# A change to a kernel

A Trainium2 kernel in raw Bass. Each change is traced through the code before it is run; then its result is given, and at the end why.

## The inputs

From the reference program:

~~~python
D_MODEL = 1024
BATCH = 1
SEQ = 512
DEPTH = 2
DEC_BATCH = 1
DEC_SEQ = 32
PAST_LEN = 512
CHUNK = 64
EPS = 1e-6
N_AB = (DEPTH + 1) // 2
N_C = DEPTH // 2
H_A = D_MODEL // 256
DK_A = 128
DV_A = 128
CONV_W = 4
A_QK = H_A * DK_A
A_V = H_A * DV_A
CONV_DIM = 2 * A_QK + A_V
H_B = D_MODEL // 256
HD_B = 128
B_W = H_B * HD_B
FOX_QBLK = 128
HQ_C = D_MODEL // 64
HKV_C = HQ_C // 4
G_C = HQ_C // HKV_C
HD_C = 64
WINDOW = 128
NB_C = WINDOW // CHUNK
H_X = 4
HD_X = 128
MEM_LEN = 256
D_FF = 4 * D_MODEL
AB_IN = CONV_DIM + A_V + 2 * H_A + 3 * B_W + H_B
AB_MIX = A_V + B_W
C_IN = (HQ_C + 2 * HKV_C) * HD_C
C_MIX = HQ_C * HD_C
kernel_name = 'hybrid_stream_gdn_fox_swa_step'
~~~

The reference program's inputs, by name, type and shape:

~~~text
x_prompt: float32 [1, 512, 1024]
mem_prompt: float32 [1, 256, 1024]
x_sample: float32 [1, 32, 1024]
state_gdn: float32 [1, 1, 4, 128, 128]
state_gdn_conv: float32 [1, 1, 3, 1536]
cache_fox_k: float32 [1, 1, 512, 4, 128]
cache_fox_v: float32 [1, 1, 512, 4, 128]
cache_fox_logf: float32 [1, 1, 512, 4]
cache_swa_k: float32 [1, 1, 128, 4, 64]
cache_swa_v: float32 [1, 1, 128, 4, 64]
cache_mem_k: float32 [2, 1, 256, 4, 128]
cache_mem_v: float32 [2, 1, 256, 4, 128]
g_mix: float32 [2, 1024]
w_in_ab: float32 [1, 1024, 3596]
conv_w_a: float32 [1, 4, 1536]
a_log_a: float32 [1, 4]
dt_bias_a: float32 [1, 4]
onorm_g_a: float32 [1, 128]
f_bias_b: float32 [1, 4]
w_out_ab: float32 [1, 1024, 1024]
w_in_c: float32 [1, 1024, 1536]
sinks_c: float32 [1, 16]
w_out_c: float32 [1, 1024, 1024]
g_mem: float32 [2, 1024]
w_xkv: float32 [2, 1024, 1024]
g_cross: float32 [2, 1024]
w_xq: float32 [2, 1024, 512]
w_xo: float32 [2, 512, 1024]
g_mlp: float32 [2, 1024]
w_up: float32 [2, 1024, 4096]
w_down: float32 [2, 4096, 1024]
g_final: float32 [1024]
~~~

## The kernel

This version passes the check below. Parts that the changes do not touch are left out, as marked.

~~~python
import concourse.bass as bass
from concourse import mybir
from contextlib import ExitStack
def build_program(nc, t):
    f32, f32r = mybir.dt.float32, mybir.dt.float32r
    ALU, ACT, AX = mybir.AluOpType, mybir.ActivationFunctionType, mybir.AxisListType
    D = t["x_prompt"].shape[2]
    NPT = t["x_prompt"].shape[1]
    NS = t["x_sample"].shape[1]
    N = NPT + NS
    HALF = N // 2
    KT = D // 128
    H = t["state_gdn"].shape[2]
# ... lines 14 to 24 left out
    TT = NPT // 128
# ... lines 26 to 57 left out
    with ctx:
# ... lines 59 to 83 left out
        sq = place("sq", [128, 2, N])
# ... lines 85 to 110 left out
        rs = place("rs", [128, 3, 2])
# ... lines 112 to 182 left out
        kd = [place(f"kd{j}", [128, H, 128], at=xh_at + 4 * H * 128 * j) for j in range(TT)] + [
# ... lines 184 to 186 left out
        um = [place(f"um{j}", [128, H, 128], at=xl_at + 4 * H * 128 * j) for j in range(TT)] + [
# ... lines 188 to 195 left out
        S = delta_buf("S", [128, 4, H, 128])
# ... lines 197 to 199 left out
        o_rows = [ua[:, 2 * H:3 * H, 128 * j:128 * j + 128] for j in range(TT)] + [um[TT][:, :, :]]
        y_split = place("y_split", [128, 2 * H, UPAD], f32r, at=ARENA)
        head_ss = rs[:, 0:2, :].rearrange("p a b -> p (a b)")
# ... lines 203 to 245 left out
        def gain(norm, k):
            return column(NORM_ROW[norm] * KT + k)
# ... lines 248 to 273 left out
        rec_pe, rec_act, rec_dve = sem("rec_pe"), sem("rec_act"), sem("rec_dve")
# ... lines 275 to 296 left out
        norm_sq, norm_ln, norm_rs, norm_mul = sem("norm_sq"), sem("norm_ln"), sem("norm_rs"), sem("norm_mul")
# ... lines 298 to 318 left out
        def fox_units():
            out = []
            for h in range(H):
                hd = slice(h * HD, (h + 1) * HD)
                for j, a, P in TOK[:TT]:
                    o = (slice(None), H + h, slice(a, a + P))
                    out.append(unit(kind="fox", P=P, q=[qb_f[:, h, a:a + P]], keys=[[(kb_f[:, h, 0:a + P], a + P)]],
                                    bias=nF[:, h, :], PT=PT0,
                                    v=[(128, [vb_n[:, c, hd]]) for c in range(j + 1)], D=HD, hi=xh[o], lo=xl[o]))
            heads = [slice(h * HD, (h + 1) * HD) for h in range(H)]
            o = (slice(None), slice(H, 2 * H), slice(NPT, N))
            out.insert(2, unit(kind="fox", P=H * NS, stack=H, q=[qb_f[:, h, NPT:N] for h in range(H)],
                               keys=[[(kpT[:, h, :], PAST), (kb_f[:, h, NPT:N], NS)] for h in range(H)],
                               bias=nF_s[:, :], PT=PT0,
                               v=[(128, [vp_n[:, c, hd] for hd in heads]) for c in range(PAST // 128)] + [
                                   (NS, [vb_n[0:NS, TT, hd] for hd in heads])], D=HD, hi=xh[o], lo=xl[o]))
            return out
        def cross_units():
            out = []
            for h in range(0, H, 2):
                for j, a, P in TOK[:TT]:
                    vv = [(128, [kv_n[:, c, (H + g) * HD:(H + g + 1) * HD] for g in (h, h + 1)])
                          for c in range(MEM // 128)]
                    o = (slice(None), slice(H + h, H + h + 2), slice(a, a + P))
                    out.append(unit(kind="cross", h=h, P=P, q=[q_x[:, g, a:a + P] for g in (h, h + 1)],
                                    keys=[[(kvT[:, g, :], MEM)] for g in (h, h + 1)], scale=1.0,
                                    PT=PTX, v=vv, D=HD, hi=xh[o], lo=xl[o]))
            o = (slice(None), slice(H, 2 * H), slice(NPT, N))
            out.insert(TT, unit(kind="cross", P=H * NS, stack=H, q=[q_x[:, g, NPT:N] for g in range(H)],
                                keys=[[(kxT[:, g, :], MEM)] for g in range(H)], scale=1.0, PT=PTX,
                                v=[(128, [vx_rows[:, c, g * HD:(g + 1) * HD] for g in range(H)])
                                   for c in range(MEM // 128)], D=HD, hi=xh[o], lo=xl[o]))
            return out
        group("fox", fox_units())
        group("cross0", cross_units())
        group("cross1", cross_units())
        QUADS = [(kv, j, a, P) for kv in range(HKV) for j, a, P in TOK]
        def quad_keys(j):
            return 128 * max(j - 1, 0), 128 * (j + 1)
        def quad_width(j):
            return quad_keys(j)[1] - quad_keys(j)[0] if j < TT else WIN + NS
        def quad_head(kv, s):
            return 4 * kv + 2 * (s % 2) + s // 2
        def seconds(u):
            return sum(j > 0 for _, j, _, _ in QUADS[:u])
        def stacks(u):
            return sum(U["stack"] > 1 for U in UNITS[:u])
        def score_bank(u, part):
            return (u % 2 if part == 0 else 2) if UNITS[u]["kind"] == "fox" else 2 * (u % 2) + part
        def out_bank(U, u):
            at = 128 if U["stack"] > 1 else 0
            bank = MP[0:U["D"], 2 + u % 2, at:at + U["P"] * U["G"]]
            groups = U["G"] * U["stack"]
            return bank.rearrange("p (g n) -> p g n", g=groups) if groups > 1 else bank
        SIZES = LEVELS[1:]
        STREAM = {0: 0, 1: 1, 2: 0, 3: 1, TT: 2}
        ROUND = {0: 0, 1: 0, 2: 1, 3: 1, TT: 0}
        WIDTH = {j: 64 if P == 128 else P for j, a, P in TOK}
        assert TT == 4 and NS <= 32
        def sizes_of(j):
            return [n for n in SIZES if 2 * n <= WIDTH[j]]
        def steps_of(j):
            sizes = sizes_of(j)
            pe = ["gram", "turns"]
            dve = ["lower", "gram"]
            for n in sizes:
                pe += [f"x{n}"] + ([f"dt{n}"] if n != sizes[-1] else []) + [f"dtt{n}"]
                dve += ([f"dt{n}"] if n != sizes[-1] else []) + [f"dtt{n}"]
            return pe + ["uw"], ["gram", "turns"] + [f"x{n}" for n in sizes] + ["uw"], dve
        INV_PE, INV_ACT, INV_DVE = zip(*[steps_of(j) for j in (0, 1, TT)])
        def count_of(steps, name, r):
            return r * len(steps) + steps.index(name) + 1
        CHUNKS = [(TT, 0)] + [(j, c) for j in range(TT) for c in range(2)]
        FIRST_TURNS = [(kind, j) for kind in ("k", "v", "g") for j in (0, 1, TT)] + [
            (kind, j) for kind in ("g", "k", "v") for j in (2, 3)]
        GROWS = [j for kind, j in FIRST_TURNS if kind == "g"]
        OUTS = [TT] + list(range(TT))
        def recurrence_order():
            def norm(name, j, h=0):
                return "norm", name, j, h
            behind = {}
            for j, n_ in zip(OUTS, OUTS[1:]):
                last = ("ws", n_ + 1, 0) if n_ + 1 < TT else ("o", n_, 1)
                for where, items in (((("ws", n_, 0)), [norm("sq", j, 0), norm("sq", j, 1)]),
                                     (("ds", n_, 0), [norm("sq", j, 2), norm("sq", j, 3)]),
                                     (("o", n_, 0), [norm("rs", j)]), (("ws", n_, 1), [norm("mul", j)]),
# ... lines 405 to 412 stand in the diff
            turns = [("turn",) + t for t in FIRST_TURNS]
            recs = recurrence_order()
            for r, tiles in enumerate(((0, 1, TT), (2, 3))):
                names = ["gram", "turns"] + [f"{w}{n}" for n in SIZES for w in ("x", "d")] + ["uw"]
                later = [x for x in recs if r and x[0][2] in (0, 1, TT)]
                for i, name in enumerate(names):
                    for j in tiles:
                        n = int(name[1:]) if name[0] in "xd" else 0
                        if n and n not in sizes_of(j):
                            continue
                        out.append(("inv", name, j))
                        if name == "uw" and j < TT:
                            out.append(("turn", "w", j))
                        if later and i:
                            out += later.pop(0)
                    if i < len(names) - 2 and turns and ROUND[turns[0][2]] == r:
                        out.append(turns.pop(0))
                for x in later:
                    out += x
            for x in recs:
                if x[0][2] in (2, 3):
                    out += x
            return out
        DELTA = delta_order()
        TURNS = [x[1:] for x in DELTA if x[0] == "turn"]
        assert len(set(TURNS)) == len(TURNS) == 4 * NTOK + TT
        SUMS = ((128, slice(0, TT), 0), (NS, slice(TT, NTOK), 4 * H * TT))
        sample_bank, w_bank, o_bank = MP[:, 3, :], MP[:, 1, 0:256], MP[:, 3, 0:256]
        def update_bank(h):
            at = 256 + 128 * (h % FLIPPED)
            return MP[:, 1 + h // FLIPPED, at:at + 128]
        def inv_bank(j, k):
            return LP[:, 2 * STREAM[j] + k, :] if j < TT else MP[:, 2 + k, :]
        def chunks_of(j):
            return [slice(c * WIDTH[j], (c + 1) * WIDTH[j]) for c in range(2 if j < TT else 1)]
        FLIPPED = H // 2
        SPREAD = [h + FLIPPED * i for h in range(FLIPPED) for i in range(2)]
        def flips(at):
            straight, turned_ = slice(at, at + FLIPPED), slice(at + FLIPPED, at + H)
            return [(gates[:, 0:TT, straight], gates_all[:, 0:TT, straight]),
                    (gates[0:64, 0:TT, turned_], gates_all[64:128, 0:TT, turned_]),
                    (gates[64:128, 0:TT, turned_], gates_all[0:64, 0:TT, turned_]),
                    (gates[:, TT, at:at + H], gates_all[:, TT, at:at + H])]
        def home(h, c):
            return c if h < FLIPPED else 1 - c
        def home_rows(j, h, c):
            return chunks_of(j)[home(h, c) if j < TT else c]
        def out_slot(j, h, c):
            return 2 * c + h % FLIPPED if j < TT else h
        def crossed(j):
            p = chunks_of(j)
            return list(zip(p, p[::-1]))
        MEM_PARTS = {4: (0, 1), 5: (2, 3, 4), 6: (5, 6, 7)}
        STORES = [0]
        PIECES = 4
        block = ctx.enter_context(nc.Block())
        IN_B = (2, 3, 4, 5, 0, 1)
        def loads_of(name):
            l = int(name[-1]) if name[-1].isdigit() else 0
            if name in ("in_a", "in_b", "in_c", "mem0", "mem1", "xq0", "xq1", "out0", "out1"):
                w, c0 = {"in_a": (t["w_in_ab"][0], 0), "in_b": (t["w_in_ab"][0], 16 * 128 + 2 * H),
                         "in_c": (t["w_in_c"][0], 0), "mem": (t["w_xkv"][l], 0), "xq": (t["w_xq"][l], 0),
                         "out": (t["w_out_ab"][0] if l == 0 else t["w_out_c"][0], 0)}[
                             name if name in ("in_a", "in_b", "in_c") else name[:-1]]
                v = w.rearrange("(k p) n -> p k n", p=128)
                return lambda i: v[:, :, bass.ds(c0 + 256 * i, 256)]
            v = t["w_xo"][l].rearrange("(k p) n -> p k n", p=128)
            return lambda i: v[:, :, bass.ds(512 * i, 512)]
        @block.sync
        def _(sp):
            for j, a, P in TOK[:TT]:
                sp.dma_start(x_rows[:, j, :], t["x_prompt"][0, a:a + P, :]).then_inc(x_loaded, 16)
            sp.dma_start(x_rows[0:NS, TT, :], t["x_sample"][0]).then_inc(x_loaded, 16)
            def load(slot, source, kt, panel):
                if not (isinstance(panel, int) and panel < 2):
                    sp.wait_ge(w_lo, PIECES * (panel - 1))
                sp.dma_start(stage[slot][:, :].rearrange("p (k n) -> p k n", k=kt), source
                             ).then_inc(w_loaded[slot], 16)
            def first_pair(name, kt=KT):
                src = loads_of(name)
# ... lines 493 to 552 left out
            sp.wait_ge(rec_dve, 2 * len(CHUNKS))
# ... lines 554 to 584 left out
        def _(pool):
# ... lines 586 to 663 left out
            for what in DELTA:
                if what == ("inv", "uw", 0):
# ... lines 666 to 673 left out
                if what[0] == "inv" and what[1] == "gram":
                    level_mask(what[2], 0)
                elif what[0] == "inv" and what[1][0] == "x" and int(what[1][1:]) < sizes_of(what[2])[-1]:
                    level_mask(what[2], SIZES.index(int(what[1][1:])) + 1)
# ... lines 678 to 682 left out
            pool.wait_ge(rec_pe, 3 * len(CHUNKS))
# ... lines 684 to 688 left out
        def _(pe):
# ... lines 690 to 765 left out
            def attention(name, also=lambda i: None):
# ... lines 767 to 783 left out
                def turn(u):
# ... lines 785 to 833 left out
                for i in range(-1, count + lag + 1):
                    if lag <= i < count + lag:
                        turn(u0 + i - lag)
# ... lines 837 to 985 left out
            def turn_in(kind, j):
                _, a, P = TOK[j]
                use = TURNS.index((kind, j))
                if use:
                    pe.wait_ge(turn_used, use)
                for h in range(H):
                    if kind == "w":
                        p = chunks_of(j)[1]
# ... lines 994 to 998 left out
                    elif kind == "o":
                        if h == 0:
                            pe.wait_ge(norm_mul, OUTS.index(j) + 1)
                        to = 2 * (h % FLIPPED) + h // FLIPPED if j < TT else h
                        mm = pe.transpose(MP[:, 0, P * to:P * to + P], o_rows[j][0:P, h, :], ident[0:P, 0:P])
# ... lines 1004 to 1007 left out
            def inverse(name, j):
                _, a, P = TOK[j]
                s, r, C = STREAM[j], ROUND[j], WIDTH[j]
                b0, b1, w, parts = inv_bank(j, 0), inv_bank(j, 1), H * C, chunks_of(j)
# ... lines 1012 to 1022 left out
                if name == "gram":
                    if r:
                        act_at("uw", r - 1)
                        pe.wait_ge(turn_used, TURNS.index(("w", j - 2)) + 1)
# ... lines 1027 to 1050 left out
                elif name[0] == "x":
                    k = sizes.index(int(name[1:]))
# ... lines 1053 to 1060 left out
                elif name[0] == "d":
                    k = sizes.index(int(name[1:]))
# ... lines 1063 to 1074 left out
                else:
                    dve_at(f"dtt{sizes[-1]}")
                    pe.wait_ge(turn_used, max(TURNS.index(("k", j)), TURNS.index(("v", j))) + 1)
# ... lines 1078 to 1083 left out
            def recurrence(name, j, c):
                _, a, P = TOK[j]
                q, p = CHUNKS.index((j, c)), chunks_of(j)[c]
                old = 2 if j == TT else c
                if name == "ws":
                    if c == 0:
                        pe.wait_ge(inv_act[STREAM[j]], count_of(INV_ACT[STREAM[j]], "uw", ROUND[j]))
                        pe.wait_ge(grow_used, GROWS.index(j) + 1)
                        if j < TT:
                            pe.wait_ge(turn_used, TURNS.index(("w", j)) + 1)
# ... lines 1094 to 1100 left out
                    if j < TT:
                        for h in SPREAD:
                            half, to = home(h, c), 128 * (h % FLIPPED)
                            mm = pe.matmul(w_bank[chunks_of(j)[half], to:to + 128],
                                           wq[j][:, h, 192 * half:192 * half + 64], S[:, old, h, :],
                                           start=(h % FLIPPED == 0), stop=True, skip_group_check=True)
                        mm.then_inc(rec_pe, 1)
                        pe.wait_ge(rec_act, q)
                        for h in SPREAD:
                            half, to = home(h, c), 128 * (h % FLIPPED)
                            pe.matmul(o_bank[chunks_of(j)[half], to:to + 128],
                                      wq[j][:, h, 64 + 64 * half:128 + 64 * half], S[:, old, h, :],
                                      start=(h % FLIPPED == 0), stop=False, skip_group_check=True)
# ... lines 1114 to 1117 left out
                elif name == "ds":
                    pe.wait_ge(rec_dve, 2 * q + 1)
                    for h in SPREAD:
                        p, n_ = home_rows(j, h, c), h % FLIPPED if j < TT else h
                        mm = pe.matmul(update_bank(h), kd[j][p, h, :], vnew[p, n_, :],
                                       start=True, stop=True, skip_group_check=True)
                elif j < TT:
                    for h in SPREAD:
                        p, to = home_rows(j, h, c), 128 * (h % FLIPPED)
                        mm = pe.matmul(o_bank[p, to:to + 128], AT[j][p, h, :], vnew[p, h % FLIPPED, :],
# ... lines 1128 to 1133 left out
            def fox_part(slot, k):
                pe.wait_ge(fox_lo, k * PIECES // KT + 1 - PIECES // 2)
                if k == H:
                    pe.wait_ge(drained, DRAINED["out0"])
                    for s in STREAMS_OF[slot]:
                        pe.wait_ge(inv_act[s], count_of(INV_ACT[s], "uw", 1))
                        pe.wait_ge(turn_used, TURNS.index(("w", s + 2)) + 1)
# ... lines 1141 to 1156 left out
            for what in DELTA:
                for slot, k in FOX_PARTS.get(what[1:], ()):
                    fox_part(slot, k)
                if what == ("turn", "o", TT - 1):
                    head_parts(0, 0)
                if what[0] != "norm":
                    {"inv": inverse, "turn": turn_in, "rec": recurrence}[what[0]](*what[1:])
# ... lines 1164 to 1176 left out
            def layer_end(l):
                if l == 0:
                    first_out0()
                    pe.wait_ge(rec_dve, 2 * len(CHUNKS))
                    pe.wait_ge(rec_act, len(CHUNKS))
# ... lines 1182 to 1239 left out
            def window_attention():
                def scores(u):
# ... lines 1242 to 1253 left out
                    else:
                        lo, hi = quad_keys(j)
                        for i in range(2):
                            for p in range(2):
                                half = slice(64 * p, 64 * p + 64)
                                mm = pe.matmul(LP[:, 2 * (u % 2) + p, i * (hi - lo):(i + 1) * (hi - lo)],
                                               q_c[half, 2 * kv + i, a:a + P], k_c[half, kv, lo:hi],
                                               start=True, stop=True, skip_group_check=True)
                    mm.then_inc(quad_scored, 1)
                def turn(u):
# ... lines 1264 to 1282 left out
                def values(u):
# ... lines 1284 to 1299 left out
                    else:
                        lo, hi = quad_keys(j)
                        parts = tuple((v_cn[:, c, heads], 128) for c in range(lo // 128, hi // 128))
# ... lines 1303 to 1331 left out
                for i in range(count + 1):
                    if i < count:
                        turn(i)
# ... lines 1335 to 1359 left out
        def _(act):
# ... lines 1361 to 1385 left out
            def square(n_, k):
# ... lines 1387 to 1389 left out
                act.activation(sq[:, k % 2, :], x[:, k, :], ACT.Square).then_inc(sq_ready, 1)
# ... lines 1391 to 1403 left out
            def attention(name, also=lambda i: None):
                u0, count = GROUP[name]
                def exps(u):
# ... lines 1407 to 1409 left out
                    for g in range(U["G"]):
                        at = slice(g * nk, (g + 1) * nk)
                        cross = U["kind"] == "cross"
                        inst = act.activation(probs_of(u, at), LP[0:P, 2 * s, at] if cross else probs_of(u, at),
                                              ACT.Exp, bias=nm[0:P, u % 3, g:g + 1], scale=1.0 if cross else -1.0,
                                              accum_out=rs[0:P, u % 3, g:g + 1])
# ... lines 1416 to 1429 left out
                def high(u):
                    U = UNITS[u]
                    act.wait_ge(o_ready, u + 1)
                    act.copy(U["hi"], out_bank(U, u)).then_inc(oh_ready, 1)
# ... lines 1434 to 1488 left out
            def conv_row(f):
                act.wait_ge(conv_dve, CW * (f + 1))
                if f % H < FLIPPED:
# ... lines 1492 to 1565 left out
            def delta_rstds(i):
# ... lines 1567 to 1582 left out
                if i % 2 == 0 and f < 2 * H:
                    if f >= 2:
                        act.wait_ge(head_sum, f - 1)
                    if f == 0:
                        act.wait_ge(conv_act, NCONV + 1)
                    act.activation(head_squares[:, f % 2, :], ua[:, f, 0:N], ACT.Square).then_inc(head_sq, 1)
            attention("fox", delta_rstds)
            act.wait_ge(ol_ready, sum(GROUP["fox"]))
            act.wait_ge(v_stored, 16 * NTOK)
            act.wait_ge(stored, 16 * STORES[0])
            act.dma_start(S[:, 2, :, :], t["state_gdn"][0, 0].rearrange("h k v -> k h v")).then_inc(s_loaded, 16)
            act.wait_ge(sum_pe, 1)
            for P, part, at in SUMS:
                nt = part.stop - part.start
                def sums(rows_, i, k):
                    return MP[0:rows_, 1, at + H * nt * i:at + H * nt * (i + k)].rearrange("p (t j h) -> p t j h",
                                                                                         t=k, h=H)
                act.activation(gsm[0:P, part, 4:12].rearrange("p j (t h) -> p t j h", t=2), sums(P, 0, 2), ACT.Exp)
                if P < 128:
                    inst = act.activation(eg[:, part, 0, :], sums(128, 2, 1)[:, 0, :, :], ACT.Exp)
                else:
                    act.activation(eg[:, part, :, 0:FLIPPED].rearrange("p j c h -> p c j h"),
                                   sums(128, 2, 2)[:, :, :, 0:FLIPPED], ACT.Exp)
                    for c in range(2):
                        act.activation(eg[:, part, c, FLIPPED:H], sums(128, 3 - c, 1)[:, 0, :, FLIPPED:H], ACT.Exp)
            inst.then_inc(sum_act, 1)
            act.wait_ge(sum_act, 1)
            def turn_in(kind, j):
                _, a, P = TOK[j]
                use = TURNS.index((kind, j))
                if kind in ("k", "o"):
                    return
                act.wait_ge(turn_done, use + 1)
                if kind == "v":
                    for h in range(H):
                        inst = act.activation(vbt[j][0:P, h, :], MP[0:P, 0, 128 * h:128 * h + 128], ACT.Copy,
                                              scale=gates[0:P, j, h:h + 1])
                elif kind == "w":
                    for c, bank in enumerate((inv_bank(j, 1), MP[:, 0, :])):
                        inst = act.copy(wq[j][:, :, 192 * c:192 * c + 64],
                                        bank[:, 0:H * 64].rearrange("p (h n) -> p h n", h=H))
                else:
                    m = GROWS.index(j)
                    if m >= 2:
                        act.wait_ge(grow_used, m - 1)
                    inst = act.activation(grow[:, m % 2, :, 0:P],
                                          MP[:, 0, 0:H * P].rearrange("p (h n) -> p h n", h=H), ACT.Exp)
                inst.then_inc(turn_used, 1)
            def inverse(name, j):
                _, a, P = TOK[j]
                s, r, C = STREAM[j], ROUND[j], WIDTH[j]
                b0, b1, w = inv_bank(j, 0), inv_bank(j, 1), H * C
                if name[0] == "d":
                    return
                act.wait_ge(inv_pe[s], count_of(INV_PE[s], name, r))
                def heads(bank, n_, rows_=P):
                    return bank[0:rows_, 0:H * n_].rearrange("p (h n) -> p h n", h=H)
                if name == "gram":
                    inst = act.activation(dec[s][0:P, :, :], heads(b0, C), ACT.Exp)
                elif name == "turns":
                    inst = act.copy(Tm[s][0:P, :, :], heads(b1, C))
                elif name[0] == "x":
                    inst = act.copy(Xm[s][0:P, :, :], heads(b0, C))
                else:
                    if j == TT:
                        act.copy(wq[j][:, :, 0:P], heads(b1, P, 128))
                    inst = act.copy(um[j][0:P, :, :], heads(b0, 128))
                inst.then_inc(inv_act[s], 1)
            def recurrence(name, j, c):
                _, a, P = TOK[j]
                if name == "o":
                    q = CHUNKS.index((j, c))
                    act.wait_ge(rec_pe, 3 * q + 3)
                    if j < TT:
                        act.copy(o_rows[j][:, 2 * c:2 * c + 2, :],
                                 o_bank.rearrange("p (s n) -> p s n", s=2)).then_inc(rec_act, 1)
                    else:
                        act.copy(o_rows[j][0:NS, :, :], sample_bank[NS:2 * NS, :].rearrange("p (h n) -> p h n", h=H)
                                 ).then_inc(rec_act, 1)
            def norm(name, j, h):
# ... lines 1663 to 1671 stand in the diff
                elif name == "rs":
                    act.wait_ge(norm_sq, n_ + 1)
                    act.activation(head_ss[0:P, :], head_ss[0:P, :], ACT.Ln, bias=eps_col[0:P, :], scale=1.0 / HD
                                   ).then_inc(norm_ln, 1)
                    act.wait_ge(norm_ln, n_ + 1)
                    if n_:
                        act.wait_ge(norm_mul, n_)
                    act.activation(head_rr[0:P, :], head_ss[0:P, :], ACT.Exp, scale=-0.5).then_inc(norm_rs, 1)
                elif name == "hi":
                    act.wait_ge(turn_used, TURNS.index(("o", j)) + 1)
                    act.copy(y_split[:, 0:H, a:a + P], z[:, :, a:a + P]).then_inc(head_hi, 1)
            for what in DELTA:
                if what == ("inv", "x16", 0):
                    act.wait_ge(w_loaded[0], 16 * (LIN["out0"][0] // 2 + 1))
                    act.copy(wh[0][:, 1024:2048], stage[0][:, 1024:2048]).then_inc(fox_hi, 1)
                if what == ("rec", "ws", 2, 0):
                    act.wait_ge(rec_pe, 1)
                    act.copy(wh[0][:, 0:1024], stage[0][:, 0:1024]).then_inc(w_hi, 1)
# ... lines 1690 to 1696 stand in the diff
                act.wait_ge(stored, 16 * STORES[0])
                for T in range(KT):
                    if T % 2:
                        split_after(f"out{l}", T)
                    square(3 * l + 1, T)
                    if T == 1:
                        act.wait_ge(mem_loaded, 16 * (l + 1))
                        for c in range(MEM // 128):
                            step(act.activation(m_squares[:, :], m_rows[:, c, :], ACT.Square,
                                                accum_out=mem_ss[:, c:c + 1]))
                            settled()
                        step(act.activation(mem_rs[:, :], mem_ss[:, :], ACT.Ln, bias=eps_col[:, :], scale=1.0 / D))
                        settled()
                        act.activation(mem_rs[:, :], mem_rs[:, :], ACT.Exp, scale=-0.5).then_inc(mem_act, 1)
                    for k in MEM_PARTS.get(T, ()):
                        act.wait_ge(mem_pe, l + 1)
                        if k >= 4:
                            act.wait_ge(mem_dve, (KT + 1) * l + k - 2)
                        at = MEM * (k // 4)
                        act.activation(mh[:, k, :], MP[:, k % 4, at:at + MEM], ACT.Copy, scale=gain(7 + l, k)
                                       ).then_inc(mem_act, 1)
                for T in range(KT):
                    if T % 2:
                        split_after(f"mem{l}", T)
                    high_part(3 * l + 1, T)
                    if T == 5:
                        act.wait_ge(cross_turned, 2 * l + 1)
                        act.copy(kxT[:, :, :].rearrange("p (b h) n -> p b (h n)", b=2), MP[:, 0:2, :]
                                 ).then_inc(cross_copied, 1)
                act.wait_ge(cross_turned, 2 * l + 2)
                for c in range(MEM // 128):
                    step(act.copy(kv_n[:, c, :].rearrange("p (b n) -> p b n", b=2), MP[:, 2 * c:2 * c + 2, :]))
                settled()
                act.nop().then_inc(cross_copied, 1)
                for i, o in ((0, "o_p_mem_k"), (1, "o_p_mem_v")):
                    store(t[o][l, 0].rearrange("(c p) h d -> p c (h d)", p=128), kv_n[:, :, 512 * i:512 * i + 512])
                make_rstd(3 * l + 1)
                p0, t0, _, tpp = LIN[f"xq{l}"]
                act.wait_ge(product_done, t0 + tpp)
                split(0, 16 * (p0 // 2 + 2))
                attention(f"cross{l}")
                act.wait_ge(product_done, t0 + 2 * tpp)
                split(1, 16 * (p0 // 2 + 2))
                for T in range(KT):
                    if T == 3:
                        split_after(f"xo{l}", T)
                    if T < KT - 4:
                        high_part(3 * l + 2, T)
                    square(3 * l + 2, T)
                for k in range(4, KT):
                    high_part(3 * l + 2, k)
                split_after(f"xo{l}", KT - 1)
                mlp(l)
            def mlp_block(l, b, last):
                p0, t0, _, _ = LIN[f"mlp{l}"]
                for i in range(4):
                    for m in range(2):
                        k = 2 * i + m
                        T = t0 + 16 * b + k
                        hcount = KT * NB * l + KT * b + k
                        act.wait_ge(product_done, T + 1)
                        if not (isinstance(hcount, int) and hcount < 2):
                            act.wait_ge(hsq_ready, hcount - 1)
                            act.wait_ge(hh_ready, hcount - 1)
                        act.activation(rel[:, k % 2, :].rearrange("p (a n) -> p a n", a=2),
                                       LP[:, 2 * (k % 2):2 * (k % 2) + 2, 0:HALF], ACT.Relu).then_inc(relu_ready, 1)
                        act.wait_ge(relu_ready, hcount + 1)
                        act.activation(hh[:, k, :], rel[:, k % 2, :], ACT.Square).then_inc(hh_ready, 1)
                    split(i % 2, 16 * ((p0 + i) // 2 + 2) + 64 * b)
                for i in range(4):
                    if last:
                        square(3 * l + 3, 2 * i)
                        next_input(l, 2 * i)
                    if last and i == 3:
                        square(3 * l + 3, 2 * i + 1)
                        next_input(l, 2 * i + 1)
                    act.wait_ge(product_done, t0 + 16 * b + 8 + 2 * (i + 1))
                    if not (last and l == 1 and i >= 2):
                        split(i % 2, 16 * ((p0 + 4 + i) // 2 + 2) + 64 * b)
                    if last and i < 3:
# ... lines 1777 to 1863 left out
        def _(dve):
# ... lines 1865 to 1873 left out
            def accumulate(n_, k):
                dve.wait_ge(sq_ready, KT * n_ + k + 1)
                if k:
                    dve.wait_ge(sq_used, KT * n_ + k)
                    dve.tensor_tensor(acc[:, :], acc[:, :], sq[:, k % 2, :], ALU.add).then_inc(sq_used, 1)
                else:
                    dve.tensor_copy(acc[:, :], sq[:, 0, :]).then_inc(sq_used, 1)
# ... lines 1881 to 1896 left out
            def attention(name, also=lambda i: None):
# ... lines 1898 to 1928 left out
                def normed(u):
# ... lines 1930 to 1932 left out
                    dve.reciprocal(rr[0:P, u % 3, 0:G_], rs[0:P, u % 3, 0:G_]).then_inc(rr_ready, 1)
# ... lines 1934 to 1939 left out
                def low(u):
                    U = UNITS[u]
                    dve.wait_ge(oh_ready, u + 1)
                    dve.tensor_tensor(U["lo"], out_bank(U, u), U["hi"].bitcast(f32), ALU.subtract
# ... lines 1944 to 2036 left out
            def attention_masks():
# ... lines 2038 to 2040 left out
                for m, w in ((dist_p, 256), (dist_s, WIN + NS)):
                    P = m.shape[0]
                    step(dve.tensor_scalar(sq[0:P, 0, 0:w], m[:, :], -1.0, None, ALU.mult))
                    settled()
                    step(dve.tensor_tensor(m[:, :], m[:, :], sq[0:P, 0, 0:w], ALU.max))
# ... lines 2046 to 2082 left out
            def turn_in(kind, j):
                _, a, P = TOK[j]
                use = TURNS.index((kind, j))
                if kind == "k":
# ... lines 2087 to 2091 left out
                    dve.tensor_tensor(kd[j][0:P, :, :], kn, over(8), ALU.mult).then_inc(turn_used, 1)
# ... lines 2093 to 2104 left out
                elif kind == "g":
# ... lines 2106 to 2110 left out
                    dve.tensor_tensor(wq[j][:, :, C:C + P], qT, grow[:, GROWS.index(j) % 2, :, 0:P], ALU.mult
                                      ).then_inc(grow_used, 1)
            def inverse(name, j):
# ... lines 2114 to 2131 left out
                elif name[0] == "d":
                    k = sizes.index(int(name[1:]))
# ... lines 2134 to 2144 left out
            def recurrence(name, j, c):
                q, p = CHUNKS.index((j, c)), chunks_of(j)[c]
                old, new = (2, 3) if j == TT else (c, 1 - c)
                if name == "ws":
                    dve.wait_ge(rec_pe, 3 * q + 1)
                    if j < TT:
                        dve.tensor_tensor(vnew[:, 0:2, :], um[j][:, 2 * c:2 * c + 2, :],
                                          w_bank.rearrange("p (s n) -> p s n", s=2),
                                          ALU.subtract).then_inc(rec_dve, 1)
                    else:
                        dve.tensor_tensor(vnew[p, :, :], um[j][p, :, :],
# ... lines 2156 to 2164 left out
            def norm(name, j, h):
                _, a, P = TOK[j]
                n_ = OUTS.index(j)
                if name == "mul":
                    dve.wait_ge(norm_rs, n_ + 1)
                    dve.tensor_tensor(o_rows[j][0:P, :, :], o_rows[j][0:P, :, :],
                                      head_rr[0:P, :].rearrange("p (h o) -> p h o", o=1).to_broadcast([P, H, 128]),
                                      ALU.mult).then_inc(norm_mul, 1)
                elif name == "lo":
                    dve.wait_ge(head_hi, n_ + 1)
                    dve.tensor_tensor(y_split[:, H:2 * H, a:a + P], z[:, :, a:a + P],
                                      y_split[:, 0:H, a:a + P].bitcast(f32), ALU.subtract).then_inc(low_done, 1)
            for what in DELTA:
                {"inv": inverse, "turn": turn_in, "rec": recurrence, "norm": norm}[what[0]](*what[1:])
# ... lines 2179 to 2392 left out
~~~

## The check

Each version is built for the chip and then run in the instruction-level simulator with its race detector on. The run must end, and the outputs must be finite and agree with the reference within bounds. A version can fail by a data race, a semaphore race, a deadlock, NaN or inf, wrong values, a read of memory that it has not written, or a refusal by the build. The simulator fills memory that was never written with NaN and refuses most reads of bytes that still belong to an earlier tile.

## Change 1, to the kernel above

~~~diff
--- before.py
+++ after.py
@@ -405,8 +405,9 @@
                                      (("ds", n_, 1), [("turn", "o", j), norm("hi", j)]), (last, [norm("lo", j)])):
                     behind.setdefault(where, []).extend(items)
             j = TT - 1
-            behind["o", j, 1] += [norm("sq", j, h) for h in range(H)] + [norm("rs", j), norm("mul", j), ("turn", "o", j),
-                                                                        norm("hi", j), norm("lo", j)]
+            behind["o", j, 0] += [norm("sq", j, 0), norm("sq", j, 1)]
+            behind["o", j, 1] += [norm("sq", j, 2), norm("sq", j, 3), norm("rs", j), norm("mul", j), ("turn", "o", j),
+                                  norm("hi", j), norm("lo", j)]
             return [[("rec", name, j, c)] + behind.get((name, j, c), []) for j, c in CHUNKS for name in ("ws", "ds", "o")]
         def delta_order():
             out = []
@@ -1663,9 +1664,12 @@
                 _, a, P = TOK[j]
                 n_ = OUTS.index(j)
                 if name == "sq":
-                    if h == 0:
-                        act.wait_ge(rec_act, CHUNKS.index((j, len(chunks_of(j)) - 1)) + 1)
-                    inst = act.activation(kd[j][0:P, h, :], o_rows[j][0:P, h, :], ACT.Square,
+                    if h == 0 and n_:
+                        act.wait_ge(norm_rs, n_)
+                    if j == TT or h % FLIPPED == 0:
+                        act.wait_ge(rec_act, CHUNKS.index((j, h // FLIPPED if j < TT else 0)) + 1)
+                    unread = um[0] if j == TT - 1 else kd[j]
+                    inst = act.activation(unread[0:P, h, :], o_rows[j][0:P, h, :], ACT.Square,
                                           accum_out=head_ss[0:P, h:h + 1])
                     if h == H - 1:
                         inst.then_inc(norm_sq, 1)
@@ -1690,7 +1694,7 @@
                 if what == ("rec", "ws", 2, 1):
                     act.wait_ge(rec_pe, 3 * CHUNKS.index((1, 1)) + 1)
                     split(1, 16 * (LIN["out0"][0] // 2 + 1))
-                if what == ("norm", "sq", TT - 1, 0):
+                if what == ("norm", "sq", TT - 1, FLIPPED):
                     act.nop().then_inc(arena_free, 1)
                 {"inv": inverse, "turn": turn_in, "rec": recurrence, "norm": norm}[what[0]](*what[1:])
             def layer_end(l):
~~~

### Trace

1. The hunks in order.
 - Hunk 1: for j = TT-1 = 3, `norm("sq", 3, 0)` and `norm("sq", 3, 1)` move behind ("o",3,0). The other two squares stay behind ("o",3,1), with rs, mul, turn, hi and lo. Order only.
 - Hunk 2: the ACT square gains a wait on `norm_rs`, its `rec_act` wait becomes per half, and its throwaway output for tile 3 becomes `um[0]` instead of `kd[3]`. Touched: `head_ss`, `o_rows`, `kd`, `um`, `norm_rs`, `rec_act`.
 - Hunk 3: the `arena_free` nop is tied to square 2 (FLIPPED = H//2 = 2, H = 4) of tile 3 instead of square 0.

2. Order lists. OUTS = [4,0,1,2,3]; CHUNKS = [(4,0),(0,0),(0,1),(1,0),(1,1),(2,0),(2,1),(3,0),(3,1)].
 - For the pair (2,3), the loop puts squares 0,1 of tile 2 behind ("ws",3,0), squares 2,3 behind ("ds",3,0), and rs 2 behind ("o",3,0). It puts mul 2 behind ("ws",3,1), and turn o and hi 2 behind ("ds",3,1). `last` is ("o",3,1), since n_+1 = 4 is not below TT, so lo 2 goes there.
 - Keys ("o",3,0) and ("o",3,1) therefore exist before the `+=`, and no KeyError arises.
 - ACT now runs o(3,0), rs 2, sq(3,0), sq(3,1), ..., hi 2, o(3,1), sq(3,2), sq(3,3), rs 3. Each square appears once, so `norm_sq` still rises once per tile.
 - PE skips "norm" items in dispatch, and the DVE `norm` handles only mul and lo. The Pool branches printed test "inv".

3. Does sq(3,0) read rows already written?
 - The copy `act.copy(o_rows[j][:, 2 * c:2 * c + 2, :], ...)` of chunk (3,0) writes slots 0,1 and raises `rec_act` to 8, as CHUNKS.index((3,0)) = 7.
 - sq(3,0) waits for h//FLIPPED = 0, thus 7+1 = 8. sq(3,1) has h%2 = 1, adds no wait and follows on the same strict FIFO queue.
 - sq(3,2) waits 8+1 = 9, the copy of slots 2,3. The slot layout is 2c + h%2, so the halves match.
 - Tile 0: sq 0 waits 2, sq 2 waits 3. Sample tile: every head waits 1. The values match the producers.

4. The weakened wait for tiles 0 to 2: could kd[j] be overwritten while PE still reads it?
 - sq(0,0) formerly waited for `rec_act` 3 and now waits for 2. The reader is `pe.matmul(update_bank(h), kd[j][p, h, :], ...)` for chunks (0,0) and (0,1).
 - sq(0,0) stands behind ("ws",1,0), after ACT has processed o(0,1), whose `act.wait_ge(rec_pe, 3 * q + 3)` with q = 2 needs 9. PE issues ds(0,1) before that o, and the Trainium skill's TensorE page says matmuls start and complete in program order.
 - ACT has already stood at rec_pe 9 before its queue reaches the square. Those reads are over; `rec_act` now has only the o_rows rows to cover.
 - Tile 2's squares sit behind ("ws",3,0), after o(2,1), with the same result.

5. Tile 3 with the early squares: kd[3] would still be read by ds(3,1), which is why the output moves. Is `um[0]` dead by then?
 - um[0] is written by ACT in inverse "uw" for j = 0 and read by DVE in `dve.tensor_tensor(vnew[:, 0:2, :], um[j][:, 2 * c:2 * c + 2, :], ...)` at (0,0) and (0,1).
 - Each read increments `rec_dve`; PE waits `rec_dve >= 2q+1` before ds, with q = 2 for (0,1), then increments `rec_pe`. ACT has waited for rec_pe 24 at o(3,0). The chain DVE read, rec_dve, PE, rec_pe, ACT is closed.

6. Do other buffers share um[0]'s bytes?
 - um[j] sits at `xl_at + 4 * H * 128 * j`, each 2048 bytes. um[0] covers the first 2048 bytes per partition.
 - With N = 544, one xl row k takes 2176 bytes, if xl has the [128, KT, N] shape its slices suggest. um[0] then lies inside xl[:, 0, :].
 - Fox low parts, still needed by out0, are `xl[o]` with row H + h, at least 4*2176 = 8704 bytes in. All four um tiles end at 8192, so they do not meet.
 - The lower half of the out0 input is y_split at ARENA, another place. um[1..3] and um[TT] are separate from um[0].
 - Later writes to xl[:, 0] belong to the next norm. DVE reaches it after lo 3, which waits `head_hi`; that follows rs 3, which waits `norm_sq` 5, so the scratch writes have finished.
 - Whatever Pool does after `pool.wait_ge(rec_pe, 3 * len(CHUNKS))` and SP after rec_dve 18 is left out. sq(3,0) and sq(3,1) now precede rec_pe 27 on ACT's queue, while sq(3,2) and sq(3,3) may run after it.

7. head_ss write-after-read. Exp of rs 2 reads head_ss; sq(3,0) writes head_ss[:, 0] directly behind it.
 - The new `act.wait_ge(norm_rs, n_)` with n_ = 4 needs four Exps: tiles 4, 0, 1, 2. rs 2 is the fourth and is earlier on ACT, so the value is met and ordered.
 - For j = 0, n_ = 1 and rs 4 stands behind ("o",0,0), before ("ws",1,0). For the sample tile n_ = 0 and the wait is skipped.
 - head_rr: rs 3 waits `norm_mul` 4, and mul 2 stands behind ("ws",3,1), before it. sq(3,0) does not touch head_rr, so mul 2 can still be pending.

8. Deadlock? Before the moved squares, ACT holds rs 2, needing norm_sq 4 (own squares) and norm_mul 3 (mul 1, from behind ("ws",2,1)). The squares need norm_rs 4 and rec_act 8, both from earlier ACT work.
 - PE's ws(3,1) needs rec_act 8, which the copy raised earlier. No new wait depends on later work, so no cycle appears.

9. The nop. It matched ("norm","sq",3,0), directly after o(3,1) on ACT; now it matches ("norm","sq",3,2), also after o(3,1), with only lo 2 (a DVE item) between.
 - Its place relative to rec_pe 27 is unchanged, and two squares have moved from after it to before it. They read `o_rows[3]` slots 0,1 and write um[0].
 - A nop is not a completion signal, says the skill's PSUM page. Those squares formerly came after the signal altogether, so a waiter had no more ordering against them than now. Consumers of `arena_free` are not printed.

10. Operand legality. The output is an f32 SBUF tile [128, 128], the same shape as kd[3]'s slice; input and accum_out are unchanged. The sum lands in head_ss columns 0 to 3, each written once per tile, and Ln waits for norm_sq 5, raised by h = 3 after its three predecessors on the FIFO.

11. Weighing. The riskiest new access is the square's scratch write to um[0]; it is closed by ACT's rec_pe 24 wait in o(3,0) with PE's `pe.wait_ge(rec_dve, 2 * q + 1)`. The added norm_rs wait covers the head_ss reuse, and the per-half rec_act values match the slots. What stays open is only omitted code sharing um[0]'s bytes. The version is expected to pass.

Verdict before the run: it passes the check (chance of passing: 87 in 100).

### Result

The version passed the check. It also gave the right result on a Trainium2 chip.

## Why change 1 passed

A near version failed with a data race:

~~~text
RaceCondition: Single-core race (core 0)
READ(kd3_146) without proper synchronization with prior op WRITE(kd3_146) which is Activation instruction #320, but this READ is only synchronized with Activation instructions through #317.
Prior Instruction I-15035 : ACT Activation wait:S[rec_act]>=8 out=[dt.float32@kd3_146_set:[[512, 128], [1, 128]], dt.float32@rs_83_set:[[6, 128], [1, 1]]] in=[dt.float32@ua_92_set+4784:[[6600, 128], [1, 128]], 0, 1, 0] func=ActivationFunctionType.Square 
[cut]
~~~

From that version to this one:

~~~diff
--- before.py
+++ after.py
@@ -1669,5 +1669,6 @@
                     if j == TT or h % FLIPPED == 0:
                         act.wait_ge(rec_act, CHUNKS.index((j, h // FLIPPED if j < TT else 0)) + 1)
-                    inst = act.activation(kd[j][0:P, h, :], o_rows[j][0:P, h, :], ACT.Square,
+                    unread = um[0] if j == TT - 1 else kd[j]
+                    inst = act.activation(unread[0:P, h, :], o_rows[j][0:P, h, :], ACT.Square,
                                           accum_out=head_ss[0:P, h:h + 1])
                     if h == H - 1:
~~~

The easiest break was the scratch output of the two squares moved behind ("o",3,0). They run while chunk (3,1) is open, and its `ds` matmul still reads `kd[j][p, h, :]` with j = 3. ACT's last PE wait is then rec_pe 24 (3*7+3), short of that matmul. `unread = um[0] if j == TT - 1 else kd[j]` moves the write away.

`um[0]` is last read by DVE at chunk (0,1). PE's ds waits rec_dve 5 there, and ACT has since waited for rec_pe 24.

The near version kept `kd[j][0:P, h, :]`. Its message shows an ACT Square waiting `S[rec_act]>=8`, writing kd3, and a READ of kd3 synchronized only through Activation #317, before that Square at #320. The reader is cut; it is likely the ds matmul of (3,1).

In the kernel before the change, the same kd write waited for rec_act 9, behind o(3,1) and its rec_pe 27, so the reads were over. The rule, from the message: a read needs synchronization with the prior write. Code and message give the case. The damage of the near version on a chip is not run.

The trace in hindsight. The forecast was right. Step 5 decided it: it named the kd[3] read by ds(3,1) as the reason for the move and closed `um[0]` through rec_dve 5 and rec_pe 24. Recounted: chunk (3,0) has index 7, so rec_act 8, which the message also shows; norm_rs 4 and norm_mul 4 also agree.



Step 6 rested on a guessed xl shape and on left-out later writes; step 9 rested on unprinted `arena_free` consumers. The pass shows no race from either on the simulator. The chip result was right as well.

To carry over. When a throwaway output is issued earlier in a chain, check that the last reader of its buffer has finished by a wait or an explicit drain already passed; if not, the output needs a further wait or an explicit drain that covers that reader, or a buffer whose readers are done.
